# A change to a kernel

A Trainium2 kernel in raw Bass. Each change is traced through the code before it is run; then its result is given, and at the end why.

## The inputs

From the reference program:

~~~python
D_MODEL = 1024
BATCH = 1
SEQ = 1024
DEPTH = 1
ATTN_HEADS = 16
ATTN_KV_HEADS = 4
ATTN_HEAD_DIM = 64
ATTN_GROUPS = ATTN_HEADS // ATTN_KV_HEADS
ATTN_WIDTH = ATTN_HEADS * ATTN_HEAD_DIM
ATTN_KV_WIDTH = ATTN_KV_HEADS * ATTN_HEAD_DIM
WINDOW = 128
ATTN_BLOCK = 128
MLSTM_HEADS = 8
MLSTM_QK_DIM = 64
MLSTM_V_DIM = 128
MLSTM_QK_WIDTH = MLSTM_HEADS * MLSTM_QK_DIM
MLSTM_V_WIDTH = MLSTM_HEADS * MLSTM_V_DIM
MLSTM_CHUNK = 64
CONV_WIDTH = 4
FORGET_BIAS_LO = 3.0
FORGET_BIAS_HI = 6.0
M_INIT = -1e30
RMS_EPS = 1e-6
SPLIT_SIZES = (ATTN_WIDTH, ATTN_KV_WIDTH, ATTN_KV_WIDTH, ATTN_WIDTH,
               MLSTM_QK_WIDTH, MLSTM_QK_WIDTH, MLSTM_V_WIDTH, MLSTM_HEADS, MLSTM_HEADS,
               MLSTM_V_WIDTH, MLSTM_V_WIDTH, D_MODEL, D_MODEL)
SPLIT_IDX = tuple(sum(SPLIT_SIZES[:i + 1]) for i in range(len(SPLIT_SIZES) - 1))
PROJ_WIDTH = sum(SPLIT_SIZES)
F_GATE_OFFSET = sum(SPLIT_SIZES[:8])
kernel_name = 'hybrid_swa_sink_mlstm_gated_merge'
def setup_inputs(seed: int = 0) -> dict:
    key = jax.random.key(seed)
    ks = jax.random.split(key, 12)
    nrm = jax.random.normal
    x = nrm(ks[0], (BATCH, SEQ, D_MODEL), jnp.float32)
    norm_w = 1.0 + 0.02 * nrm(ks[1], (DEPTH, D_MODEL), jnp.float32)
    w_in = nrm(ks[2], (DEPTH, D_MODEL, PROJ_WIDTH), jnp.float32) * (D_MODEL ** -0.5)
    b_in = 0.01 * nrm(ks[3], (DEPTH, PROJ_WIDTH), jnp.float32)
    b_in = b_in.at[:, F_GATE_OFFSET:F_GATE_OFFSET + MLSTM_HEADS].add(
        jnp.linspace(FORGET_BIAS_LO, FORGET_BIAS_HI, MLSTM_HEADS, dtype=jnp.float32))
    attn_sinks = 0.5 * nrm(ks[4], (DEPTH, ATTN_HEADS), jnp.float32)
    conv_w = nrm(ks[5], (DEPTH, CONV_WIDTH, 2 * MLSTM_QK_WIDTH), jnp.float32) * (CONV_WIDTH ** -0.5)
    conv_b = 0.01 * nrm(ks[6], (DEPTH, 2 * MLSTM_QK_WIDTH), jnp.float32)
    mlstm_norm_w = 1.0 + 0.02 * nrm(ks[7], (DEPTH, MLSTM_V_WIDTH), jnp.float32)
    w_branch_attn = nrm(ks[8], (DEPTH, ATTN_WIDTH, D_MODEL), jnp.float32) * (ATTN_WIDTH ** -0.5)
    w_branch_mlstm = nrm(ks[9], (DEPTH, MLSTM_V_WIDTH, D_MODEL), jnp.float32) * (MLSTM_V_WIDTH ** -0.5)
    w_out = nrm(ks[10], (DEPTH, D_MODEL, D_MODEL), jnp.float32) * (D_MODEL ** -0.5)
    final_norm_w = 1.0 + 0.02 * nrm(ks[11], (D_MODEL,), jnp.float32)
    return {'x': x, 'norm_w': norm_w, 'w_in': w_in, 'b_in': b_in, 'attn_sinks': attn_sinks,
            'conv_w': conv_w, 'conv_b': conv_b, 'mlstm_norm_w': mlstm_norm_w,
            'w_branch_attn': w_branch_attn, 'w_branch_mlstm': w_branch_mlstm,
            'w_out': w_out, 'final_norm_w': final_norm_w}
def setup_inputs(seed=0):
    import zlib
    import numpy as np
    out = dict(_drawn_inputs(seed))
    spreads = {}
    factors = {'norm_w': 6.757,
     'attn_sinks': 200.0,
     'conv_b': 64.0,
     'mlstm_norm_w': 110.849,
     'final_norm_w': 22.621}
    for name, (base, spread) in spreads.items():
        noise = np.random.default_rng([zlib.crc32(name.encode()), seed]).standard_normal(out[name].shape)
        drawn = base * np.exp(spread * noise) if base else spread * noise
        out[name] = __import__('jax').numpy.asarray(drawn.astype(out[name].dtype))
    for name, factor in factors.items():
        out[name] = (out[name] * factor).astype(out[name].dtype)
    return out
~~~

## The kernel

This version passes the check below. Parts that the changes do not touch are left out, as marked.

~~~python
import concourse.bass as bass
from concourse import mybir
from contextlib import ExitStack
F32 = mybir.dt.float32
F32R = mybir.dt.float32r
BF16 = mybir.dt.bfloat16
I8 = mybir.dt.int8
ALU = mybir.AluOpType
ACT = mybir.ActivationFunctionType
AXX = mybir.AxisListType.X
ds = bass.ds
P = 128
D = 1024
T = 1024
KT = D // P
# ... lines 16 to 18 left out
MH, MK, MV = 8, 64, 128
PAIRS = MH // 2
EPS = 1e-6
NEG = -1e30
BANK = 512
KB = 1024
# ... lines 25 to 32 left out
KH = KT // 2
PRODUCT = KH * TERMS
PAIR = 7 * PRODUCT
WPAIRS = 32
BPAIRS = KT // 2
SPAIRS = WPAIRS + BPAIRS
# ... lines 39 to 58 left out
def final(i, count):
    return isinstance(i, int) and i == count - 1
# ... lines 61 to 64 left out
def chunk_at(pairs, c, half):
    each = (pairs * PAIR - PAIR - 24 - 56) // (2 * NB)
    return PAIR + 24 + each * 15 * (2 * c + half) // 16
def chunks_end(pairs):
    return PAIR + 24 + (pairs * PAIR - PAIR - 24 - 56) // (2 * NB) * 2 * NB
def build(nc, x, norm_w, w_in, b_in, sinks, conv_w, conv_b, mnorm_w, wba, wbm, w_out, fnorm_w, out):
    ctx = ExitStack()
# ... lines 72 to 77 stand in the diff
        EV_AT = W_AT + 34 * KB
        M_AT = EV_AT + 8 * KB
# ... lines 80 to 93 left out
        h22, s1, s4 = h_block("h22", 4), h_block("s1", 5), h_block("s4", 6)
# ... lines 95 to 105 left out
        BLOCKS = (h11, s2, h12, s3, h22, s1, s4)
# ... lines 107 to 113 left out
        w11 = at("w11", W_AT, [P, KH, P])
        w21 = at("w21", W_AT + 2 * KB, [P, KH, P])
        w12 = at("w12", W_AT + 4 * KB, [P, KH, P])
        w22 = at("w22", W_AT + 6 * KB, [P, KH, P])
        t1 = at("t1", W_AT + 8 * KB, [P, KH, P])
        t2 = at("t2", W_AT + 10 * KB, [P, KH, P])
        t4 = at("t4", W_AT + 12 * KB, [P, KH, P])
# ... lines 121 to 123 left out
        ring2, ring3, ring4 = ring(2, 14), ring(3, 18), ring(4, 22)
        ring0, ring1 = ring(0, 26), ring(1, 30)
# ... lines 126 to 135 left out
        ev = at("ev", EV_AT, [P, 2, T])
# ... lines 137 to 208 left out
        us_hi = sb("us_hi", [P, BANK], F32R)
        x_early = at("x_early", kept[0], [P, T])
        c_rows = [sb("c_rows0", [P, T]), at("c_rows1", M_AT + 16416, [P, T])]
        ps = ctx.enter_context(nc.psum_tensor("ps", [P, 8, BANK], F32))
# ... lines 213 to 215 left out
        UM_POOL = 3
# ... lines 217 to 219 left out
        scr_k = nc.dram_tensor("k_scratch", [KV, HD, T], F32).ap()
        scr_v = nc.dram_tensor("v_scratch", [KV, P, NB, HD], F32).ap()
        scr_c = nc.dram_tensor("c_scratch", [MH, T], F32).ap()
        scr_if = nc.dram_tensor("gates_scratch", [2, MH, T], F32).ap()
        scr_end = nc.dram_tensor("ends_scratch", [2, MH * NB, 1], F32).ap()
        scr_before = nc.dram_tensor("before_scratch", [MH, NB], F32).ap()
        scr_decay = nc.dram_tensor("decay_scratch", [MH * NB, 1], F32).ap()
# ... lines 227 to 233 stand in the diff
        scr_g = nc.dram_tensor("gm_scratch", [KT, P, T], F32).ap()
        params_in = sem("params_in")
# ... lines 236 to 253 left out
        s_hi = sem("s_hi")
# ... lines 255 to 266 left out
        w21_in = sem("w21_in")
        w12_in = sem("w12_in")
        w22_in = sem("w22_in")
        sum_made = sem("sum_made")
        w1_hi = sem("w1_hi")
        w2_hi = sem("w2_hi")
        w3_hi = sem("w3_hi")
        w4_hi = sem("w4_hi")
        w5_hi = sem("w5_hi")
        w6_hi = sem("w6_hi")
        w7_hi = sem("w7_hi")
        w1_ready = sem("w1_ready")
        w2_ready = sem("w2_ready")
        w3_ready = sem("w3_ready")
        w4_ready = sem("w4_ready")
        w5_ready = sem("w5_ready")
        w6_ready = sem("w6_ready")
        w7_ready = sem("w7_ready")
        p1_done = sem("p1_done")
        p2_done = sem("p2_done")
        p3_done = sem("p3_done")
        p4_done = sem("p4_done")
        p5_done = sem("p5_done")
        p6_done = sem("p6_done")
        p7_done = sem("p7_done")
        a_copied = sem("a_copied")
        b_out = sem("b_out")
        c_out = sem("c_out")
        c11_out = sem("c11_out")
        c12_out = sem("c12_out")
        c21_out = sem("c21_out")
        c22_out = sem("c22_out")
# ... lines 299 to 344 left out
        us_made = sem("us_made")
        us_out = sem("us_out")
        u_in = [sem(f"u_in{n}") for n in range(7)]
        u_hi = sem("u_hi")
        u_split = sem("u_split")
# ... lines 350 to 369 left out
        passed = sem("passed")
# ... lines 371 to 373 left out
        def token_half(h):
            return slice(h * BANK, (h + 1) * BANK)
# ... lines 376 to 381 left out
        def y_part(o, j, h, half=True):
# ... lines 383 to 389 left out
        def roots(o, tiles):
            first = 0 if o % 2 else 4
# ... lines 392 to 411 left out
        def product_bank(q, third):
            if third is None:
                return (BANK_A, BANK_B, BANK_C, BANK_D, BANK_A, BANK_B, BANK_C)[q]
            return THIRDS[(7 * third + q) % 3]
# ... lines 416 to 432 left out
        wba_cols = wba.rearrange("(k p) n -> p k n", p=P)
# ... lines 434 to 438 left out
        def _(sp):
# ... lines 440 to 510 left out
            def mlstm_weights(p):
# ... lines 512 to 519 left out
                sp.sem_inc(passed, 1)
                for j in range(2):
                    sp.dma_start(ev[:, j, :], scr_u[ds(p + KH * j, 1)].rearrange("a p n -> p (a n)")).then_inc(us_in, 16)
                pair_weights(i + 3, GM0 + 2 * P * p, GM0 + P + 2 * P * p)
                if not final(p, PAIRS):
                    pair_weights(i + 4, MQ0 + P + P * p, MK0 + P + P * p)
            ended(sp, PAIRS, mlstm_weights)
# ... lines 527 to 541 stand in the diff
                if n in (0, 2, 4):
                    half, rows = ((0, 0), None, (0, 1), None, (1, 1))[n]
                    src = scr_u[KH * rows:KH * rows + KH, :, token_half(half)]
                else:
# ... lines 546 to 559 stand in the diff
            def second_branch_weights(t):
                sp.dma_start(w_raw[slot(t)][:], wbm_cols[:, :, (t - BM) * P:(t - BM + 1) * P]).then_inc(w_in_sem[slot(t)], 16)
            def u_block(n):
                sp.dma_start(UM_f[:, n, 1], scr_m[2 * n:2 * n + 2].rearrange("a p n -> p a n")).then_inc(u_in[n], 16)
            sp.wait_ge(mu_out, 16 * PAIRS)
            sp.wait_ge(w3_ready, SPAIRS)
# ... lines 566 to 570 left out
            def weights(t0, tiles):
                cols = [c if isinstance(c, int) else sp.snap(c) for _, _, c in tiles]
                need = [n if isinstance(n, int) else sp.snap(n) for n in (t0 + j - 1 for j, _, _ in tiles)]
                for (j, src, _), c, n in zip(tiles, cols, need):
                    sp.wait_ge(w_split, n)
                    sp.sem_inc(passed, 1)
                    s = slot(BM + j)
                    sp.dma_start(w_raw[s][:], src[:, :, ds(c, P)]).then_inc(w_in_sem[s], 16)
            def output_weights(blocks):
                for half, dst in blocks:
                    first = BANK if dst in (f_o21, f_o22) else 0
                    sp.dma_start(dst[:], wo_rows[:, KH * half:KH * half + KH, first:first + BANK]).then_inc(wo_in, 16)
            sp.wait_ge(p4_done, SPAIRS)
            sp.wait_ge(p5_done, SPAIRS)
            sp.wait_ge(p3_done, SPAIRS)
# ... lines 586 to 632 left out
        def _(pool):
# ... lines 634 to 652 left out
            pool.sem_inc(consts_made, 1)
            def split(src, hi, lo):
                nc.gpsimd.tensor_tensor(hi, src, zero_col[:].to_broadcast(list(src.shape)), ALU.add)
                pool.drain()
                nc.gpsimd.tensor_tensor(lo, src, hi.bitcast(F32), ALU.subtract).then_inc(w_split, 1)
# ... lines 658 to 662 left out
            def add(dst, a, b, op=ALU.add):
                return nc.gpsimd.tensor_tensor(flat(dst), flat(a), flat(b), op)
            def low(raw_or_sum, ring_slot):
                hi, lo = ring_slot
                return nc.gpsimd.tensor_tensor(flat(lo[:]), flat(raw_or_sum[:]), flat(hi[:]).bitcast(F32), ALU.subtract)
            pool.wait_ge(first_w_hi, 1)
            for part, made in ((slice(0, KH), first_w_lo), (slice(KH, KT), w_split)):
                nc.gpsimd.tensor_tensor(flat(w_lo[0][:, part, :]), flat(w_raw[0][:, part, :]),
                                        flat(w_hi[0][:, part, :]).bitcast(F32), ALU.subtract).then_inc(made, 1)
            pool.wait_ge(w_in_sem[GATES], landed(GATES))
            split(gate_raw, w_hi[GATES][:, :, 0:P // 2], w_hi[GATES][:, :, P // 2:P])
            pool.wait_ge(x_norm, NB)
            split_tile(2, 2)
# ... lines 676 to 720 stand in the diff
                nc.gpsimd.tensor_tensor(a22, a21, a22, ALU.add)
                nc.gpsimd.tensor_tensor(a21, a11, a21, ALU.subtract)
                pool.drain()
                nc.gpsimd.tensor_tensor(a11, a22, a11, ALU.subtract)
                pool.drain()
                nc.gpsimd.tensor_tensor(a12, a12, a11, ALU.subtract).then_inc(us_made, 1)
            weights_of_pair(0)
            with pool.Fori(1, WPAIRS - 3) as i:
# ... lines 729 to 748 stand in the diff
            def split_tiles(i):
                for j in range(2):
# ... lines 751 to 763 left out
            o_sum(o_t1, 0, 1, 0, 0, 0, every).then_inc(sum_made, 1)
            pool.wait_ge(w1_hi, SPAIRS + 1)
            sub(o_ring[0][1][:], merged_part(0, 0, 0), o_ring[0][0][:].bitcast(F32)).then_inc(w1_ready, 1)
# ... lines 767 to 773 left out
            o_sum(o_t2, 1, 1, None, o_t1, 0, late).then_inc(sum_made, 1)
            o_sum(o_t3, 1, 1, 0, 1, 0, late).then_inc(sum_made, 1)
            pool.drain()
            o_sum(o_t4, 1, 0, None, o_t2, 0, late).then_inc(sum_made, 1)
            pool.wait_ge(w6_hi, SPAIRS + 1)
# ... lines 779 to 800 left out
        def _(pe):
# ... lines 802 to 909 left out
            def product_2(i, lo, hi, third):
# ... lines 911 to 914 left out
                if hi == PRODUCT:
                    mm.then_inc(p2_done, 1)
            def product_7(i, lo, hi, third):
                if lo == 0:
                    pe.wait_ge(w7_ready, i + 1)
                    if third is None:
                        until(pe, c_out, i)
                    else:
                        pe.wait_ge(a_copied, i + 1)
                mm = terms(product_bank(3, third), ring3, s3, lo, hi)
                if hi == PRODUCT:
                    mm.then_inc(p7_done, 1)
            def product_4(i, lo, hi, third):
                if lo == 0:
                    pe.wait_ge(w4_ready, i + 1)
                    pe.wait_ge(a_copied if third is None else b_out, i + 1)
                mm = terms(product_bank(4, third), ring0, h22, lo, hi)
                if hi == PRODUCT:
                    mm.then_inc(p4_done, 1)
            def product_5(i, lo, hi, third):
                if lo == 0:
                    pe.wait_ge(w5_ready, i + 1)
                    pe.wait_ge(b_out if third is None else c11_out, i + 1)
                mm = terms(product_bank(5, third), ring1, s1, lo, hi)
                if hi == PRODUCT:
                    mm.then_inc(p5_done, 1)
            def product_3(i, lo, hi, third):
                if lo == 0:
                    pe.wait_ge(w3_ready, i + 1)
                    pe.wait_ge(c11_out if third is None else c_out, i + 1)
                mm = terms(product_bank(6, third), ring4, s4, lo, hi)
# ... lines 946 to 959 stand in the diff
            pe.wait_ge(s_ready, 3)
            pairs(0, PRODUCT, 2 * PRODUCT)
            turn_attention_v(1)
            pairs(0, 2 * PRODUCT, 5 * PRODUCT)
            turn_gates()
            pairs(0, 5 * PRODUCT, 6 * PRODUCT)
            pe.wait_ge(s_ready, 4)
            pairs(0, 6 * PRODUCT, PAIR)
            def scores(n):
                for j in range(2):
                    for half in range(2):
                        first = n * P if n == 0 else (n - 1) * P + 64 * half
# ... lines 972 to 980 left out
            def attention_step(g):
                i0 = 1 + 3 * g
# ... lines 983 to 1047 left out
            def mlstm_step(p):
                i0 = 13 + 5 * p
# ... lines 1050 to 1117 left out
                more(count * PAIR)
            def turn_h(p):
                pe.wait_ge(m_h, p + 1)
                for j in range(2):
                    for c in range(NB):
                        mm = nc.tensor.transpose(ps[:, X[2 * j + c // 4], (c % 4) * P:(c % 4 + 1) * P],
# ... lines 1124 to 1132 stand in the diff
                    pairs(WPAIRS + 1, 3 * PRODUCT, PAIR)
                else:
                    pairs(WPAIRS + a, 0, PAIR)
            def branch(t, s, part, first=None, freed=False, highs=None):
                pe.wait_ge(w_split, t + 1)
                pe.wait_ge(tile_out, t - 1)
                for m in range(MMS):
# ... lines 1140 to 1160 left out
                    mm = nc.tensor.matmul(ps[:, 2 * s + b, :], w[:, k, :], part(k)[(0, 1, 0)[term]][:, token_half(b)],
# ... lines 1162 to 1164 left out
                mm.then_inc(tile_done, 1)
            def um_landed(k):
# ... lines 1167 to 1175 stand in the diff
                branch(BM + 2 * i, 1, um_part, None if later(i) else um_landed, highs=None if later(i) else um_high)
                if not later(i):
                    pe.wait_ge(c12_out, SPAIRS)
                branch(BM + 1 + 2 * i, 0, um_part, None, final(i, KT // 2))
            ended(pe, KT // 2, branch_m_step)
            def output_pair(o):
                i = SPAIRS + o
                bank_a, bank_b, bank_c, bank_d = O_BANKS[o % 2]
                def w2_rest():
                    pe.wait_ge(w2_ready, i + 2)
                pe.wait_ge(w1_ready, i + 1)
# ... lines 1187 to 1190 left out
                if o >= 2:
                    pe.wait_ge(c12_out, i - 1)
                terms(bank_a, o_ring[0], o11, 0, PRODUCT).then_inc(p1_done, 1)
                if o == 0:
                    pe.wait_ge(w2_ready, i + 1)
                    terms(bank_c, o_ring[2], o12, 0, PRODUCT, late=w2_rest).then_inc(p2_done, 1)
                pe.wait_ge(w6_ready, i + 1)
                terms(bank_b, o_ring[1], o_s2, 0, PRODUCT).then_inc(p6_done, 1)
                if o:
                    pe.wait_ge(w2_ready, i + 2)
                    terms(bank_c, o_ring[2], o12, 0, PRODUCT).then_inc(p2_done, 1)
                pe.wait_ge(w4_ready, i + 1)
                pe.wait_ge(a_copied, i + 1)
# ... lines 1204 to 1229 left out
        def _(act):
# ... lines 1231 to 1270 left out
            def high(ring_slot, raw_or_sum):
# ... lines 1272 to 1382 left out
            def attention_step(g):
                i0 = 1 + 3 * g
# ... lines 1385 to 1428 left out
                for n in range(NB + 3):
# ... lines 1430 to 1461 left out
                    if n == (7 if final(g, KV) else 9):
                        act.wait_ge(u_half, g + 1)
                        act.dma_start(scr_u[ds(2 * g, 2)].rearrange("a p n -> p a n")[:, :, token_half(0)],
                                      silu_z[:, :, token_half(0)]).then_inc(u_half_out, 16)
# ... lines 1466 to 1469 left out
                act.dma_start(scr_u[ds(2 * g, 2)].rearrange("a p n -> p a n")[:, :, token_half(1)],
                              silu_z[:, :, token_half(1)]).then_inc(u_out, 16)
# ... lines 1472 to 1480 left out
            def mlstm_step(p):
                i0 = 13 + 5 * p
                last = final(p, PAIRS)
# ... lines 1484 to 1491 stand in the diff
                            act.wait_ge(gm_out, 16 * p)
                        else:
                            act.wait_ge(ga_out, 16 * KV)
                    after(q, i0, ev_part(0, 0))
# ... lines 1496 to 1502 left out
                def after_o(q):
                    if q == 0:
                        act.wait_ge(m_conv, 2 * (p + 1))
                    after(q, i0 + 2, raw_part(0, 0))
                def after_gm(q):
                    if q == 0:
                        act.drain()
# ... lines 1510 to 1516 stand in the diff
                            block_high(n)
                def after_next(q):
# ... lines 1519 to 1521 left out
                    after(q, i0 + 4, raw_part(0, 0))
# ... lines 1523 to 1535 left out
                def tanh_z(m):
                    j, h = m % 2, m // 2
                    if m == 0:
                        act.drain()
                        act.wait_ge(c12_out, i0 + 2)
# ... lines 1541 to 1563 left out
                if later(p):
                    act.dma_start(scr_m[ds(2 * p - 2, 2)].rearrange("a p n -> p a n"), mz[:]).then_inc(mu_out, 16)
# ... lines 1566 to 1578 left out
                def sum_squares(c):
# ... lines 1580 to 1584 left out
                        ins = A(junk[:], v1[:, c, j, 0:MV], ACT.Square, scale=den_inv[:, c, j:j + 1],
                                accum_out=sumsq[:, 2 * c + j:2 * c + j + 1])
# ... lines 1587 to 1602 stand in the diff
                        m = c - 1
                        act.wait_ge(m_prod, 8 * p + c)
                        act.wait_ge(m_state, 8 * p + m)
                        for j in range(2):
                            ins = A(inter[:, j, :], inter_ps(slice(0, P), j), ACT.Copy, scale=tok_gate[:, m, 1, j:j + 1])
# ... lines 1608 to 1617 left out
                        load_c_rows(p + 1)
                    if c > 1:
# ... lines 1620 to 1625 stand in the diff
                sum_squares(NB - 1).then_inc(m_sumsq, 1)
                retire(chunks_end(count) + 20)
                if not last:
                    head_roots(p)
                retire(count * PAIR)
# ... lines 1631 to 1635 left out
            def store_gm(p):
                act.drain()
                act.wait_ge(c12_out, 13 + 5 * p + 4)
                act.dma_start(scr_g[ds(2 * p, 2)].rearrange("a p n -> p a n"), ev[:]).then_inc(gm_out, 16)
            def block_high(n):
                act.wait_ge(u_in[n], 16)
                A(BLOCKS[n][0][:], u_raw[n][:], ACT.Copy).then_inc(u_hi, 1)
            ended(act, PAIRS, mlstm_step)
            act.wait_ge(ga_out, 16 * KV)
            def gate_row(j, stored, k):
                act.dma_start(ev[:, j, :], stored[ds(k, 1)].rearrange("a p n -> p (a n)")).then_inc(gate_in[j], 16)
            def gate_tanh_of(j, n):
                act.wait_ge(gate_in[j], 16 * n)
                A(ev[:, j, :], ev[:, j, :], ACT.Tanh, scale=0.5).then_inc(gate_tanh, 1)
            def first_high(t):
                s = slot(t)
                act.wait_ge(w_in_sem[s], landed(t))
                A(w_hi[s][:], w_raw[s][:], ACT.Copy).then_inc(first_w_hi, 1)
            for a in range(BPAIRS):
                i, last = WPAIRS + a, a == BPAIRS - 1
                for q in range(7):
                    if q == 0 and a == 0:
                        act.wait_ge(m_prod, NB * PAIRS)
                    if q == 0 and a == 1:
                        act.wait_ge(mz_used, 6 * PAIRS)
# ... lines 1661 to 1672 stand in the diff
                            act.wait_ge(a_gated, 2 * a)
                        for j in range(2):
                            gate_row(j, scr_a, ROWS_OF[a][j])
                    if q == 1 and a == 2:
                        act.wait_ge(mu_ready, PAIRS)
                        act.dma_start(scr_m[KT - 2:KT].rearrange("a p n -> p a n"), mz[:]).then_inc(mu_out, 16)
                    if q == 4 and last:
                        act.wait_ge(w6_ready, SPAIRS)
                        act.wait_ge(w5_ready, SPAIRS)
                        first_high(BM)
                        for k in range(KT):
                            act.wait_ge(u_in[k // 2], 32)
                            A(um_part(k)[0], um_full(k), ACT.Copy).then_inc(u_hi, 1)
# ... lines 1686 to 1688 left out
                    if q == 6:
                        if last:
                            act.wait_ge(p3_done, SPAIRS)
# ... lines 1692 to 1694 left out
            def output_high(hi, f):
                A(hi[:], f[:], ACT.Copy).then_inc(wo_hi_ready, 1)
# ... lines 1697 to 1855 left out
        def _(dve):
# ... lines 1857 to 1981 left out
            def attention_step(g):
                i0 = 1 + 3 * g
# ... lines 1984 to 2057 left out
                for n in range(NB + 3):
# ... lines 2059 to 2079 left out
                    if n == (6 if final(g, KV) else 8):
# ... lines 2081 to 2084 left out
                        dve.sem_inc(u_half, 1)
# ... lines 2086 to 2092 left out
            def mlstm_step(p):
                i0 = 13 + 5 * p
# ... lines 2095 to 2105 left out
                def after_mz(q):
# ... lines 2107 to 2110 left out
                            dve.wait_ge(scores_done, NB * KV)
                    after(q, i0 + 1, (R_MZ + 2 * p, R_MZ + 2 * p + 1), mz_dest)
# ... lines 2113 to 2121 stand in the diff
                def retire(position):
                    for q in range(done[0], position // PRODUCT):
# ... lines 2124 to 2170 left out
                def branch_sums():
                    dve.wait_ge(us_in, 32 * (p + 1))
                    dve.sem_inc(passed, 1)
                    a11, a21, a12, a22 = [ev[:, j, token_half(h)] for j in range(2) for h in range(2)]
                    V.tensor_tensor(a22, a21, a22, ALU.add)
                    V.tensor_tensor(a21, a11, a21, ALU.subtract)
                    dve.drain()
# ... lines 2178 to 2187 stand in the diff
                    num = ps[:, X[2], 0:2 * (MV + 1)]
# ... lines 2189 to 2191 left out
                    if c < NB - 1:
                        first, second = [state_ps(slice(0, P), half) for half in range(2)]
# ... lines 2194 to 2211 left out
                for c in range(NB + 1):
# ... lines 2213 to 2215 left out
                    if c < NB:
# ... lines 2217 to 2223 left out
                                                  tok_gate[:, c, 2, j:j + 1], 0.5, ALU.mult, ALU.mult)
# ... lines 2225 to 2236 stand in the diff
                        if c in (6, 7) and not last:
# ... lines 2238 to 2269 left out
            def block_low(n):
                dve.wait_ge(u_hi, n + 1)
                V.tensor_tensor(BLOCKS[n][1][:], u_raw[n][:], BLOCKS[n][0][:].bitcast(F32), ALU.subtract).then_inc(u_split, 1)
            ended(dve, PAIRS, mlstm_step)
            def gated_a(a, j):
                n = ROWS_OF[a][j]
                dve.wait_ge(gate_tanh, 2 * a + j + 1)
# ... lines 2277 to 2283 stand in the diff
                for q in range(7):
                    after(q, i, (None, None), a_part(a))
# ... lines 2286 to 2292 stand in the diff
                            normalised_h(PAIRS - 1)
                    elif q in (1, 2):
                        gated_a(a - 1, q - 1)
                    if a == 1 and q == 4:
                        gated_h(PAIRS - 1)
# ... lines 2298 to 2307 left out
            def first_low_2(part):
                V.tensor_tensor(o_ring[2][1][:, part, :], merged_part(1, 0, 0)[:, part, :],
                                o_ring[2][0][:, part, :].bitcast(F32), ALU.subtract).then_inc(w2_ready, 1)
            for n in range(KT):
                i, j = divmod(n, 2)
                last = n == KT - 1
                if n == 1:
                    dve.wait_ge(wo_in, 16 * 4)
                    V.tensor_tensor(f_s1[:], f_o21[:], f_o22[:], ALU.add).then_inc(wo_sum, 1)
                    V.tensor_tensor(f_s3[:], f_o11[:], f_o21[:], ALU.subtract).then_inc(wo_sum, 1)
# ... lines 2318 to 2495 left out
~~~

## The check

Each version is built for the chip and then run in the instruction-level simulator with its race detector on. The run must end, and the outputs must be finite and agree with the reference within bounds. A version can fail by a data race, a semaphore race, a deadlock, NaN or inf, wrong values, a read of memory that it has not written, or a refusal by the build. The simulator fills memory that was never written with NaN and refuses most reads of bytes that still belong to an earlier tile.

## Change 1, to the kernel above

~~~diff
--- before.py
+++ after.py
@@ -72,6 +72,7 @@
     with ctx:
         def sem(name):
             return ctx.enter_context(nc.semaphore(name))
+        US_FIRST, US_ALL = 48, 80
         BASE = 16512
         H_AT = BASE
         W_AT = H_AT + 112 * KB
@@ -227,7 +228,7 @@
         scr_u = nc.dram_tensor("u_scratch", [KT, P, T], F32).ap()
         scr_m = nc.dram_tensor("m_scratch", [KT, P, T], F32).ap()
         scr_us = nc.dram_tensor("u_sums_scratch", [2, 2, KH, P, BANK], F32).ap()
-        scr_uh = nc.dram_tensor("u_sum_high_scratch", [KH, P, BANK], F32).ap()
+        scr_uh = nc.dram_tensor("u_sum_high_scratch", [2, KH, P, BANK], F32).ap()
         scr_s = nc.dram_tensor("s_scratch", [2, P, KH, BANK], F32).ap()
         scr_split = nc.dram_tensor("s_split_scratch", [2, 2, P, KH, BANK], F32).ap()
         scr_a = nc.dram_tensor("ga_scratch", [KT, P, T], F32).ap()
@@ -527,15 +528,21 @@
             def branch_weights(a):
                 n, (n1, n2) = WPAIRS + a, ROWS_OF[a]
                 first, second = slice(n1 * P, (n1 + 1) * P), slice(n2 * P, (n2 + 1) * P)
+                def lower_left():
+                    sp.wait_ge(sum_made, 4 * n)
+                    sp.wait_ge(w2_ready, n)
+                    sp.dma_start(w21[:], wba_cols[:, KH:KT, first]).then_inc(w21_in, 16)
                 sp.wait_ge(w1_ready, n)
                 sp.dma_start(w11[:], wba_cols[:, 0:KH, first]).then_inc(w11_in, 16)
-                sp.wait_ge(w2_ready, n)
-                sp.dma_start(w21[:], wba_cols[:, KH:KT, first]).then_inc(w21_in, 16)
+                if a != 1:
+                    lower_left()
                 if a == 0:
                     sp.wait_ge(p1_done, WPAIRS)
                     tokens_block(0)
                 sp.wait_ge(w7_ready, n)
                 sp.dma_start(w12[:], wba_cols[:, 0:KH, second]).then_inc(w12_in, 16)
+                if a == 1:
+                    lower_left()
                 sp.wait_ge(w3_ready, n)
                 sp.dma_start(w22[:], wba_cols[:, KH:KT, second]).then_inc(w22_in, 16)
             def tokens_block(n):
@@ -546,14 +553,16 @@
                     j, h = {1: (0, 0), 3: (0, 1), 5: (1, 1), 6: (1, 0)}[n]
                     src = scr_us[j, h]
                 into = u_raw[n][:]
-                if n == 6:
-                    sp.dma_start(s4[0][:].bitcast(F32), scr_uh.rearrange("k p n -> p k n")).then_inc(u_in[n], 16)
-                    into = s4[1][:].bitcast(F32)
+                if n >= 5:
+                    high, into = BLOCKS[n][0][:].bitcast(F32), BLOCKS[n][1][:].bitcast(F32)
+                    sp.dma_start(high, scr_uh[6 - n].rearrange("k p n -> p k n")).then_inc(u_in[n], 16)
                 sp.dma_start(into, src.rearrange("k p n -> p k n")).then_inc(u_in[n], 16)
             branch_weights(0)
-            sp.wait_ge(us_out, 32 * PAIRS)
+            sp.wait_ge(us_out, US_ALL * (PAIRS - 1) + US_FIRST)
             for n, done in ((1, p6_done), (2, p2_done), (3, p7_done), (4, p4_done), (5, p5_done), (6, p3_done)):
                 sp.wait_ge(done, WPAIRS)
+                if n == 5:
+                    sp.wait_ge(us_out, US_ALL * PAIRS)
                 tokens_block(n)
             for a in range(1, BPAIRS):
                 branch_weights(a)
@@ -676,45 +685,84 @@
             pool.wait_ge(tile_done, 2)
             split_tile(3, 1)
             split_tile(4, 0)
-            def sums(i, hook=None):
+            def first_sum(i):
                 pool.drain()
                 pool.wait_ge(w11_in, 16 * i + 16)
                 pool.wait_ge(w12_in, 16 * i + 16)
                 add(t1[:], w12[:], w11[:], ALU.subtract).then_inc(sum_made, 1)
                 pool.drain()
+            def second_sum(i):
                 pool.wait_ge(w22_in, 16 * i + 16)
                 add(t2[:], w22[:], t1[:], ALU.subtract).then_inc(sum_made, 1)
+            def third_sum():
                 add(w12[:], w22[:], w12[:], ALU.subtract).then_inc(sum_made, 1)
+            def fourth_sum(i):
+                pool.wait_ge(w21_in, 16 * i + 16)
+                add(t4[:], w21[:], t2[:], ALU.subtract).then_inc(sum_made, 1)
+            def low_1(i):
+                pool.wait_ge(w1_hi, i + 1)
+                low(w11, ring0).then_inc(w1_ready, 1)
+            def low_2(i):
+                pool.wait_ge(w2_hi, i + 1)
+                low(w21, ring2).then_inc(w2_ready, 1)
+            def low_3(i):
+                pool.wait_ge(w3_hi, i + 1)
+                low(w22, ring4).then_inc(w3_ready, 1)
+            def low_4(i):
+                pool.wait_ge(w4_hi, i + 1)
+                low(t4, ring0).then_inc(w4_ready, 1)
+            def low_5(i):
+                pool.wait_ge(w5_hi, i + 1)
+                low(t1, ring1).then_inc(w5_ready, 1)
+            def low_6(i):
+                pool.wait_ge(w6_hi, i + 1)
+                low(t2, ring1).then_inc(w6_ready, 1)
+            def low_7(i):
+                pool.wait_ge(w7_hi, i + 1)
+                low(w12, ring3).then_inc(w7_ready, 1)
+            def sums(i, hook=None):
+                first_sum(i)
+                second_sum(i)
+                third_sum()
                 if hook is not None:
                     hook()
                 if later(i):
-                    pool.wait_ge(w1_hi, i + 1)
-                    low(w11, ring0).then_inc(w1_ready, 1)
-                pool.wait_ge(w6_hi, i + 1)
-                low(t2, ring1).then_inc(w6_ready, 1)
-                pool.wait_ge(w21_in, 16 * i + 16)
-                add(t4[:], w21[:], t2[:], ALU.subtract).then_inc(sum_made, 1)
+                    low_1(i)
+                low_6(i)
+                fourth_sum(i)
             pool.wait_ge(w1_hi, 1)
             low(w11, ring0).then_inc(w1_ready, 1)
             pool.wait_ge(tile_done, 4)
             sums(0)
-            def weights_of_pair(i, new_tokens=False, hook=None):
-                pool.wait_ge(w2_hi, i + 1)
-                low(w21, ring2).then_inc(w2_ready, 1)
-                pool.wait_ge(w7_hi, i + 1)
-                low(w12, ring3).then_inc(w7_ready, 1)
-                if not new_tokens:
-                    pool.wait_ge(w3_hi, i + 1)
-                    low(w22, ring4).then_inc(w3_ready, 1)
-                pool.wait_ge(w4_hi, i + 1)
-                low(t4, ring0).then_inc(w4_ready, 1)
-                if new_tokens:
-                    pool.wait_ge(w3_hi, i + 1)
-                    low(w22, ring4).then_inc(w3_ready, 1)
-                pool.wait_ge(w5_hi, i + 1)
-                low(t1, ring1).then_inc(w5_ready, 1)
-                if not final(i, SPAIRS):
-                    sums(i + 1, hook)
+            def lows_of_pair(i):
+                low_2(i)
+                low_7(i)
+                low_3(i)
+                low_4(i)
+                low_5(i)
+            def weights_of_pair(i, hook=None):
+                lows_of_pair(i)
+                sums(i + 1, hook)
+            def first_branch_pair(i):
+                first_sum(i)
+                second_sum(i)
+                third_sum()
+                low_1(i)
+                low_6(i)
+                low_2(i)
+                low_7(i)
+                fourth_sum(i)
+                low_4(i)
+                low_5(i)
+                low_3(i)
+            def branch_pair(i):
+                first_sum(i)
+                low_1(i)
+                second_sum(i)
+                low_6(i)
+                third_sum()
+                fourth_sum(i)
+                lows_of_pair(i)
             def last_branch_sums():
                 pool.wait_ge(us_in, 32 * PAIRS)
                 a11, a21, a12, a22 = [ev[:, j, token_half(h)] for j in range(2) for h in range(2)]
@@ -729,20 +777,20 @@
                 weights_of_pair(i)
             weights_of_pair(WPAIRS - 3, hook=last_branch_sums)
             weights_of_pair(WPAIRS - 2)
-            weights_of_pair(WPAIRS - 1)
-            weights_of_pair(WPAIRS, new_tokens=True)
+            lows_of_pair(WPAIRS - 1)
+            first_branch_pair(WPAIRS)
             for i in range(WPAIRS + 1, SPAIRS):
-                weights_of_pair(i)
+                branch_pair(i)
             for j in range(2):
                 s = slot(BM + j)
                 if j == 0:
                     pool.wait_ge(p2_done, SPAIRS)
                 if j == 1:
-                    pool.wait_ge(u_hi, 6 + UM_POOL + 1)
-                    pool.wait_ge(u_split, 6 + 2)
+                    pool.wait_ge(u_hi, 5 + UM_POOL + 1)
+                    pool.wait_ge(u_split, 5 + 2)
                     nc.gpsimd.tensor_tensor(um_part(UM_POOL)[1], um_full(UM_POOL), um_part(UM_POOL)[0].bitcast(F32),
                                             ALU.subtract).then_inc(um_3_ready, 1)
-                    pool.wait_ge(u_split, 6 + KT - 1)
+                    pool.wait_ge(u_split, 5 + KT - 1)
                 pool.wait_ge(first_w_hi, j + 2)
                 nc.gpsimd.tensor_tensor(flat(w_lo[s][:]), flat(w_raw[s][:]), flat(w_hi[s][:]).bitcast(F32), ALU.subtract)\
                     .then_inc(w_split, 1)
@@ -946,14 +994,9 @@
                 if hi == PRODUCT:
                     mm.then_inc(p3_done, 1)
             ORDER = (product_1, product_6, product_2, product_7, product_4, product_5, product_3)
-            def pairs(i0, lo, hi, thirds=False, blocks=None):
+            def pairs(i0, lo, hi, thirds=False):
                 for q in range(lo // PRODUCT, (hi + PRODUCT - 1) // PRODUCT):
                     a, b = max(lo - q * PRODUCT, 0), min(hi - q * PRODUCT, PRODUCT)
-                    if blocks is not None:
-                        if q < 6:
-                            pe.wait_ge(blocks, q + 1)
-                        else:
-                            pe.wait_ge(u_in[q], 32)
                     if a < b:
                         ORDER[q % 7](i0 + q // 7, a, b, q // 7 if thirds else None)
             pairs(0, 0, PRODUCT)
@@ -1124,9 +1167,48 @@
                                                  v1[:, c, j, 0:MV], ident[:])
                 mm.then_inc(m_h_turned, 1)
             ended(pe, PAIRS, mlstm_step)
+            def first_branch_pair(i):
+                def part(bank, weights, tokens, first=False, last=False):
+                    for k in range(KH):
+                        mm = nc.tensor.matmul(ps[:, bank, :], weights[:, k, :], tokens[:, k, :], start=first and k == 0,
+                                              stop=last and k == KH - 1)
+                    return mm
+                def in_parts(n, ring_slot, w_low):
+                    hi, lo = BLOCKS[n]
+                    if n < 5:
+                        pe.wait_ge(u_hi, n + 1)
+                    else:
+                        pe.wait_ge(u_in[n], 32)
+                    part(product_bank(n, None), ring_slot[0], hi, first=True)
+                    pe.wait_ge(w_low, i + 1)
+                    part(product_bank(n, None), ring_slot[1], hi)
+                    if n < 5:
+                        pe.wait_ge(u_split, n + 1)
+                    return part(product_bank(n, None), ring_slot[0], lo, last=True)
+                pe.wait_ge(w1_hi, i + 1)
+                pe.wait_ge(c21_out, i)
+                in_parts(0, ring0, w1_ready).then_inc(p1_done, 1)
+                pe.wait_ge(w6_hi, i + 1)
+                pe.wait_ge(c22_out, i)
+                in_parts(1, ring1, w6_ready).then_inc(p6_done, 1)
+                pe.wait_ge(w2_hi, i + 1)
+                pe.wait_ge(c12_out, i)
+                in_parts(2, ring2, w2_ready).then_inc(p2_done, 1)
+                pe.wait_ge(w7_hi, i + 1)
+                pe.wait_ge(c_out, i)
+                in_parts(3, ring3, w7_ready).then_inc(p7_done, 1)
+                pe.wait_ge(w4_hi, i + 1)
+                pe.wait_ge(a_copied, i + 1)
+                in_parts(4, ring0, w4_ready).then_inc(p4_done, 1)
+                pe.wait_ge(w5_hi, i + 1)
+                pe.wait_ge(b_out, i + 1)
+                in_parts(5, ring1, w5_ready).then_inc(p5_done, 1)
+                pe.wait_ge(w3_hi, i + 1)
+                pe.wait_ge(c11_out, i + 1)
+                in_parts(6, ring4, w3_ready).then_inc(p3_done, 1)
             for a in range(BPAIRS):
                 if a == 0:
-                    pairs(WPAIRS, 0, PAIR, blocks=u_split)
+                    first_branch_pair(WPAIRS)
                 elif a == 1:
                     pairs(WPAIRS + 1, 0, 3 * PRODUCT)
                     turn_h(PAIRS - 1)
@@ -1167,9 +1249,9 @@
                 if k == UM_POOL:
                     pe.wait_ge(um_3_ready, 1)
                 else:
-                    pe.wait_ge(u_split, 6 + (k + 1 if k < UM_POOL else k))
+                    pe.wait_ge(u_split, 5 + (k + 1 if k < UM_POOL else k))
             def um_high(k):
-                pe.wait_ge(u_hi, 6 + k + 1)
+                pe.wait_ge(u_hi, 5 + k + 1)
             def branch_m_step(i):
                 if not later(i):
                     pe.wait_ge(c22_out, SPAIRS)
@@ -1484,8 +1566,33 @@
                 count = 4 if last else 5
                 z_chunks = (3, 4, 5, 7) if last else (2, 3, 4, 5)
                 done = [0]
-                us_chunk = 4 if last else 3
-                us_store = 6 if last else 4
+                split_4, store_4, split_1, store_1 = ((4, 1), (5, 1), (7, 0), (8, 0)) if last else \
+                    ((1, 1), (2, 1), (3, 1), (4, 1))
+                def branch_step(step):
+                    if step == split_4:
+                        act.wait_ge(us_made, 3 * p + 1)
+                        act.sem_inc(passed, 1)
+                        A(us_hi[:], ev[:, 1, token_half(0)], ACT.Copy).then_inc(s_hi, 1)
+                    if step == store_4:
+                        act.drain()
+                        act.wait_ge(us_made, 3 * p + 2)
+                        act.dma_start(scr_us[:, 0, ds(p, 1)].rearrange("j a p n -> p j (a n)"), ev[:, :, token_half(0)])\
+                            .then_inc(us_out, 16)
+                        act.dma_start(scr_us[0, 1, ds(p, 1)].rearrange("a p n -> p (a n)"), ev[:, 0, token_half(1)])\
+                            .then_inc(us_out, 16)
+                        act.dma_start(scr_uh[0, ds(p, 1)].rearrange("a p n -> p (a n)"), us_hi[:].bitcast(F32))\
+                            .then_inc(us_out, 16)
+                    if step == split_1:
+                        act.wait_ge(us_out, US_ALL * p + US_FIRST)
+                        act.sem_inc(passed, 1)
+                        A(us_hi[:], ev[:, 1, token_half(1)], ACT.Copy).then_inc(s_hi, 1)
+                    if step == store_1:
+                        act.drain()
+                        act.wait_ge(us_made, 3 * p + 3)
+                        act.dma_start(scr_us[1, 1, ds(p, 1)].rearrange("a p n -> p (a n)"), ev[:, 1, token_half(1)])\
+                            .then_inc(us_out, 16)
+                        act.dma_start(scr_uh[1, ds(p, 1)].rearrange("a p n -> p (a n)"), us_hi[:].bitcast(F32))\
+                            .then_inc(us_out, 16)
                 def after_v(q):
                     if q == 0:
                         if later(p):
@@ -1510,7 +1617,6 @@
                         act.wait_ge(c12_out, i0 + 3)
                         for j in range(2):
                             A(raw[:, j, 3:], raw[:, j, 3:], ACT.Tanh, scale=0.5).then_inc(o_tanh, 1)
-                        act.wait_ge(us_out, 32 * (p + 1))
                     after(q, i0 + 3, ev_part(0, 0))
                     if last:
                         for n in {1: (0,), 4: (1,), 5: (2, 3), 6: (4,)}.get(q, ()):
@@ -1587,16 +1693,7 @@
                     return ins
                 for c in range(NB + 1):
                     retire(chunk_at(count, c, 0))
-                    if c == us_chunk:
-                        act.wait_ge(us_made, 2 * p + 1)
-                        act.sem_inc(passed, 1)
-                        A(us_hi[:], ev[:, 1, token_half(0)], ACT.Copy).then_inc(s_hi, 1)
-                    if c == us_store:
-                        act.drain()
-                        act.wait_ge(us_made, 2 * p + 2)
-                        act.dma_start(scr_uh[ds(p, 1)].rearrange("a p n -> p (a n)"), us_hi[:].bitcast(F32)).then_inc(us_out, 16)
-                        act.dma_start(scr_us[:, :, ds(p, 1)].rearrange("j h a p n -> p (j h) (a n)"),
-                                      ev[:].rearrange("p j (h n) -> p (j h) n", h=2)).then_inc(us_out, 16)
+                    branch_step((c, 0))
                     if c == 0:
                         place_v(1)
                     if c > 1:
@@ -1620,6 +1717,7 @@
                         sum_squares(c - 2)
                     if c < NB:
                         retire(chunk_at(count, c, 1))
+                        branch_step((c, 1))
                         if c in z_chunks:
                             tanh_z(z_chunks.index(c))
                 retire(chunks_end(count))
@@ -1661,12 +1759,10 @@
                     if q == 0 and a == 3:
                         act.wait_ge(m_h_turned, PAIRS)
                     after(q, i, a_part(a)(0, 0), last)
-                    if a == 0 and q == 0:
-                        block_high(5)
                     if a == 0 and q == 2:
                         store_gm(PAIRS - 1)
                         head_roots(PAIRS - 1)
-                    if q == 3 and not last:
+                    if q == (3 if a else 5) and not last:
                         if a == 0:
                             act.wait_ge(gm_out, 16 * PAIRS)
                         else:
@@ -2113,9 +2209,11 @@
                 def after_o(q):
                     after(q, i0 + 2, (R_O + 2 * p, R_O + 2 * p + 1), raw_part)
                 def after_gm(q):
+                    if q == 3:
+                        dve.wait_ge(us_out, US_ALL * (p + 1))
                     after(q, i0 + 3, (R_GM + 2 * p, R_GM + 2 * p + 1), ev_part)
                     if last:
-                        for n in {2: (0,), 5: (1,), 6: (2, 3)}.get(q, ()):
+                        for n in {2: (0,), 4: (1,), 6: (2, 3)}.get(q, ()):
                             block_low(n)
                 def after_next(q):
                     after(q, i0 + 4, (R_MQ + 1 + p, R_MK + 1 + p), raw_part)
@@ -2178,10 +2276,10 @@
                     V.tensor_tensor(a11, a22, a11, ALU.subtract)
                     dve.drain()
                     V.tensor_tensor(a12, a12, a11, ALU.subtract).then_inc(us_made, 1)
-                def branch_sum_low():
-                    dve.wait_ge(s_hi, 4 + p + 1)
+                def branch_sum_low(half):
+                    dve.wait_ge(s_hi, 4 + 2 * p + half + 1)
                     dve.sem_inc(passed, 1)
-                    part = ev[:, 1, token_half(0)]
+                    part = ev[:, 1, token_half(half)]
                     V.tensor_tensor(part.bitcast(F32R), part, us_hi[:].bitcast(F32), ALU.subtract).then_inc(us_made, 1)
                 def advance(c):
                     dve.wait_ge(m_prod, 8 * p + c + 1)
@@ -2225,12 +2323,16 @@
                         ins.then_inc(m_sT, 1)
                     if c:
                         denominators(c - 1)
-                    if c == 2 and not last:
+                    if c == 1 and not last:
                         branch_sums()
-                    if c == (5 if last else 3):
-                        branch_sum_low()
+                    if c == (5 if last else 2):
+                        branch_sum_low(0)
+                    if c == 4 and not last:
+                        branch_sum_low(1)
                     if c < NB:
                         retire(chunk_at(count, c, 1))
+                        if c == 7 and last:
+                            branch_sum_low(1)
                         if c in z_chunks:
                             silu_z_part(z_chunks.index(c))
                             dve.drain()
@@ -2277,7 +2379,7 @@
                 V.scalar_tensor_tensor(merged[:, n, :], ev[:, j, :], 1.0, merged[:, n, :], ALU.add, ALU.mult)\
                     .then_inc(a_gated, 1)
             def second_low(k):
-                dve.wait_ge(u_hi, 6 + k + 1)
+                dve.wait_ge(u_hi, 5 + k + 1)
                 V.tensor_tensor(um_part(k)[1], um_full(k), um_part(k)[0].bitcast(F32), ALU.subtract).then_inc(u_split, 1)
             for a in range(BPAIRS):
                 i, last = WPAIRS + a, a == BPAIRS - 1
@@ -2286,7 +2388,6 @@
                     if a == 0:
                         if q == 1:
                             block_low(4)
-                            block_low(5)
                         if q in (4, 5):
                             gated_z(PAIRS - 1, q - 4)
                         if q == 6:
~~~

### Trace

1. Hunks in order.
   - New constants `US_FIRST, US_ALL = 48, 80`.
   - `scr_uh` gains a leading dimension of 2.
   - SP `branch_weights`: the w21 load gains a `sum_made` wait and moves after w12 for a=1.
   - `tokens_block`: block 5 (s1) is loaded as a high and a low part, like block 6.
   - SP `us_out` waits become 288, then 320 before n=5.
   - Pool: sums and lows are split into helpers, with new orders for pairs 32 and 33–35. The `u_hi`/`u_split` bases go from 6 to 5.
   - PE: `pairs` loses `blocks`; `first_branch_pair` is added.
   - Act: `branch_step` makes two splits and two stores per p. The `us_out` wait in `after_gm`, `block_high(5)` and the old single store go. The gate-row load for a=0 moves from q=3 to q=5.
   - DVE: a `us_out` wait at gm q=3; `branch_sums` at c=1; two `branch_sum_low` calls; `block_low(1)` at q=4; `block_low(5)` removed.

2. Shapes of the new stores. `scr_us[:, 0, ds(p,1)]` is [2,1,P,512] and maps to [P,2,512], matching `ev[:, :, token_half(0)]`. `scr_us[0,1,ds(p,1)]` and `scr_us[1,1,ds(p,1)]` are [1,P,512], mapped to [P,512]. All four quarters of `scr_us` are covered. `tokens_block` takes n=5 from (1,1) with `scr_uh[1]`, and n=6 from (1,0) with `scr_uh[0]`. In `branch_sums`, (1,1) holds a21+a22, which is s1, and (1,0) holds s4. The values land in the right blocks.

3. `us_out` counts. `store_4` issues three DMAs (+48) and `store_1` two (+32), so 80 per p. Act waits `US_ALL * p + US_FIRST` before split_1, and `store_1` comes later on the same queue, so no later increment can fill the 48. The Trainium skill's DMA page warns that two DMAs sharing one semaphore can fill each other's count; here act's wait is the full sum of all DMAs issued so far. SP's 320 is such a sum too; its 288 leaves out the last `store_1`, which act issues only after its own wait for 288.

4. Is `us_hi` overwritten while being stored? split_1 follows the 48 wait, which covers the `scr_uh[0]` store. split_4 of p+1 waits `us_made` 3(p+1)+1. For p+1 ≤ 2, DVE raises it after its own `us_out >= 80(p+1)`. For p=3, Pool raises it, but `store_gm(2)` makes act wait for `c12_out` 27, which DVE reaches after that wait; the call's place for middle trips is unprinted.

5. Act's removed wait in `after_gm`: can it overwrite `ev` under a store? PRODUCT=12 and PAIR=84. For count=5, each=16 and `chunk_at` = 108+15(2c+half). gm q=0 retires at position 264, so at (5,1). split_1 at (3,1) has already waited for the first 48, which frees (0,0), (1,0) and (0,1). Only (1,1) is read by `store_1`. DVE waits for 80(p+1) before gm q=3, reached at (6,1), later than `store_1` at (4,1). DVE's destinations for q=1,2 are in unprinted lines. Winograd's chain needs P1+P6 in one place and adds P7 at q=3 in another, which fits (1,1) being first written at q=3.

6. Handshake, p=0. DVE c=1 raises `us_made` to 1; act (1,1) splits, `s_hi`=5. DVE c=2 low(0) waits 4+0+0+1=5 and makes 2; act (2,1) stores. Act (3,1) gives `s_hi`=6; DVE c=4 waits 6 and makes 3; act (4,1) stores. Last p=3: Pool makes 10, act (4,1), DVE c=5 (11), store at (5,1), split at (7,0), DVE after retire (7,1) makes 12, store at (8,0). DVE waits `s_hi` 11 and 12, equal to act's counts. Each wait looks to an earlier place in the other program. For count=4, each=10; position 264 falls only at `chunks_end`=268, after all of it.

7. Does `branch_sums` at c=1 come before SP's load? SP's lines before `sem_inc(passed, 1)` are left out. The preceding pair's weights depend on lows whose highs belong before position 138, so no printed line forms a cycle.

8. SP w21 for a=0: `sum_made >= 128` is four sums for pairs 0–31, all before pair 32 needs w21. For a=1, 132 needs `fourth_sum(32)`, whose w21 is already loaded. This wait protects w21, since `low_2(32)` now precedes `fourth_sum(32)`. `sum_made` still rises first, second, third, fourth in every order, so the highs read matching counts. No final sum is issued past pair 35.

9. Pool data hazards. `second_sum` reads t1 after the drain in `first_sum`. `fourth_sum` reads t2 after `low_6`, whose `w6_hi` wait follows act's read of the finished t2. `low_7` waits for `w7_hi` after the third sum. t1, t2 and t4 are rewritten only after the earlier pair's lows and highs.

10. PE `first_branch_pair(32)` frees banks by `c21_out`, `c22_out`, `c12_out`, `c_out` at 32 and `a_copied`, `b_out`, `c11_out` at 33. These agree with the printed waits of products 7, 4, 5 and 3 and with bank reuse A,B,C,D,A,B,C. Each product runs 12 matmuls: start on the first high, stop on the last low. hi·hi, lo·hi and hi·lo are all present. Operands are guarded by `w*_hi`, `w*_ready`, `u_hi` and `u_split`; blocks 5 and 6 by `u_in` 32, two DMAs each. s1 is overwritten only after `p5_done` 32.

11. Token counts. Act highs blocks 0–4, so `u_hi`=5; DVE lows 0–4, so `u_split`=5. `block_low(1)` at q=4 matches act's `block_high(1)` at q=4. PE P4(32) needs `u_split` 5, from DVE after P6(32); no cycle. The um waits use 5 everywhere printed; the total 5+7=12 equals `5 + KT - 1`. `u_in[0..3]` still reach 32 with `u_block`.

12. Can `branch_pair(33)` deadlock? Pool waits `w1_hi` and `w6_hi` before `third_sum(33)`. Act's high of w12 must wait for `sum_made` 135. If act issued that high before high 1 the two would lock. Ring0 is free only after P4(32), ring3 after P7(32), so that act order is conceivable. The lines of act's `after` are left out; no printed line establishes the cycle. `first_branch_pair` does all three sums before `low_1`, so it is free of this question.

13. Act's gate rows for a=0 now load at q=5. DVE's first use is `gated_a(0, 0)` at a=1, q=1. Where `gate_tanh_of` is called is left out; a call at a=0, q=4 would hang, and nothing printed shows one.

14. Weighing: the printed counts, shapes and overwrites close. The riskiest new order is `low_1` before `third_sum` in `branch_pair`, undecided by the printed lines; the riskiest access is DVE's write of `ev` (1,1), closed by `dve.wait_ge(us_out, US_ALL * (p + 1))`. A pass is forecast, with deadlock the main alternative.

Verdict before the run: it passes the check (chance of passing: 66 in 100).

### Result

The version passed the check.

## Why change 1 passed

A near version deadlocked:

~~~text
DeadlockException: Deadlock detected!
simulate(): machine quiescent with 8 timeline(s) still parked — deadlock:
  Core 0: DVE waits for ACT, ACT waits for DVE.
  The program has branches, so an instruction said to be still to come may never run.
  Core 0: DVE is stuck at I-10677 (TensorTensor, kernel.py:2301): m_inter (Sem202) is 27 and must be >= 28. ACT I-8372 (Activation, kernel.py:1704) would add 1, but comes 4 instructions after I-8367, where ACT is stuck.
  Core 0: ACT is stuck at I-8367 (DMACopy, kernel.py:1592): us_made (Sem219) is 11 and must be >= 12. DVE I-10686 (TensorTensor, kernel.py:2283) would add 1, but comes 8 instructions after I-10677, where DVE is stuck.
[cut]
~~~

From that version to this one:

~~~diff
--- before.py
+++ after.py
@@ -2328,8 +2328,10 @@
                     if c == (5 if last else 2):
                         branch_sum_low(0)
-                    if c == (8 if last else 4):
+                    if c == 4 and not last:
                         branch_sum_low(1)
                     if c < NB:
                         retire(chunk_at(count, c, 1))
+                        if c == 7 and last:
+                            branch_sum_low(1)
                         if c in z_chunks:
                             silu_z_part(z_chunks.index(c))
~~~

For the last p, act stores the (1,1) quarter of `ev` at `store_1` = (8, 0), and first waits `us_made >= 3 * p + 3` = 12. That wait stands ahead of the rest of act's c = 8 work, including the `inter` activation. DVE must therefore raise 12 before anything in its own c = 8 that needs that activation. It does: `if c == 7 and last:` calls `branch_sum_low(1)` after `retire(chunk_at(count, c, 1))`. Its own wait, `s_hi` 12, is met by act's split at (7, 0).

The near version made the call at c = 8. Its message shows DVE waiting for `m_inter` 28 at I-10677, while act's increment, I-8372, comes 4 instructions after I-8367, the DMACopy stuck at `us_made` 11 of 12. DVE's raise, I-10686, comes 8 instructions after its own stuck instruction. Likely that DVE wait sits in `advance(c - 1)`, which precedes the old call; the wait itself is not printed. The rule comes from the code and the message: each engine runs its program in order, so a handshake must not close a cycle. For earlier p the same pair stands at c = 4 on DVE and (4, 1) on act, so act's c = 4 first-half work precedes its wait.

On a chip. No chip run of this version is shown, and a pass in the simulator leaves that open.

The trace in hindsight. The forecast was right. Step 6 decided it: DVE raises 12 after `retire` (7, 1), act stores at (8, 0), and split_1 at (7, 0) gives `s_hi` 12. It compared places but did not list what act's c = 8 wait holds back, the `inter` activation DVE needs. Step 14 then put the risk elsewhere.

Steps 4, 5, 7, 12 and 13 leaned in part on unprinted lines, and step 5's account of which quarter q=1,2 write is a guess. The pass settles the doubts of steps 7, 12 and 13 for the simulator: no cycle at `passed`, none from `low_1` before `third_sum`, and no hang at the gate rows.

To carry over. When a handshake between two in-order engines moves inside a loop, list what each blocked wait holds back on its engine, and check that the other engine needs none of it before its increment. Do this separately for the last trip where its places differ.
